# A change to a kernel

A Trainium2 kernel in Tile. Each change is traced through the code before it is run; then its result is given, and at the end why.

## The inputs

From the reference program:

~~~python
D_MODEL = 1024
BATCH = 1
SEQ = 512
DEPTH = 2
HEAD_DIM = 128
N_MEM_TOK = 256
MEM_HEADS = 4
MEM_W = MEM_HEADS * HEAD_DIM
A_GROUPS = ((128, 1), (512, 4), (2048, 16))
N_A_GROUPS = len(A_GROUPS)
A_HEADS = 8
A_W = A_HEADS * HEAD_DIM
B_Q_HEADS = 8
B_KV_HEADS = 2
B_GROUP = B_Q_HEADS // B_KV_HEADS
B_W = B_Q_HEADS * HEAD_DIM
B_KV_W = B_KV_HEADS * HEAD_DIM
MIX_W = A_W
BRANCH_W = MIX_W + MEM_W
IN_A = 3 * N_A_GROUPS * A_W + MEM_W + BRANCH_W
IN_B = B_W + 2 * B_KV_W + MEM_W + BRANCH_W
ROPE_THETA = 500000.0
ROT_DIM_A = HEAD_DIM // 4
AXIAL_THETA = 10000.0
GRID_W = 64
Q_BLOCK = 128
EPS = 1e-6
N_A = (DEPTH + 1) // 2
N_B = DEPTH // 2
kernel_name = 'hybrid_dilated_axial_gqa_encoder'
_drawn_inputs = setup_inputs
def setup_inputs(seed: int = 0) -> dict:
    key = jax.random.key(seed)
    ks = jax.random.split(key, 16)
    nrm = jax.random.normal
    f32 = jnp.float32
    return {
        'x': nrm(ks[0], (BATCH, SEQ, D_MODEL), f32),
        'mem': nrm(ks[1], (BATCH, N_MEM_TOK, D_MODEL), f32),
        'norm_g': 1.0 + 0.01 * nrm(ks[2], (DEPTH, D_MODEL), f32),
        'mem_norm_g': 1.0 + 0.01 * nrm(ks[3], (DEPTH, D_MODEL), f32),
        'w_mem_kv': nrm(ks[4], (DEPTH, D_MODEL, 2 * MEM_W), f32) * D_MODEL ** -0.5,
        'mem_qn_g': 1.0 + 0.01 * nrm(ks[5], (DEPTH, HEAD_DIM), f32),
        'mem_kn_g': 1.0 + 0.01 * nrm(ks[6], (DEPTH, HEAD_DIM), f32),
        'w_out': nrm(ks[7], (DEPTH, BRANCH_W, D_MODEL), f32) * BRANCH_W ** -0.5,
        'w_in_a': nrm(ks[8], (N_A, D_MODEL, IN_A), f32) * D_MODEL ** -0.5,
        'qn_a': 1.0 + 0.01 * nrm(ks[9], (N_A, N_A_GROUPS, HEAD_DIM), f32),
        'kn_a': 1.0 + 0.01 * nrm(ks[10], (N_A, N_A_GROUPS, HEAD_DIM), f32),
        'w_in_b': nrm(ks[11], (N_B, D_MODEL, IN_B), f32) * D_MODEL ** -0.5,
        'qn_b': 1.0 + 0.01 * nrm(ks[12], (N_B, HEAD_DIM), f32),
        'kn_b': 1.0 + 0.01 * nrm(ks[13], (N_B, HEAD_DIM), f32),
    }
def setup_inputs(seed=0):
    import zlib
    import numpy as np
    out = dict(_drawn_inputs(seed))
    spreads = {}
    factors = {'norm_g': 8.0,
     'mem_norm_g': 8.0,
     'mem_qn_g': 8.0,
     'mem_kn_g': 8.0,
     'qn_a': 8.0,
     'kn_a': 8.0,
     'qn_b': 8.0,
     'kn_b': 8.0}
    for name, (base, spread) in spreads.items():
        noise = np.random.default_rng([zlib.crc32(name.encode()), seed]).standard_normal(out[name].shape)
        drawn = base * np.exp(spread * noise) if base else spread * noise
        out[name] = __import__('jax').numpy.asarray(drawn.astype(out[name].dtype))
    for name, factor in factors.items():
        out[name] = (out[name] * factor).astype(out[name].dtype)
    return out
~~~

## The kernel

This version passes the check below. Parts that the changes do not touch are left out, as marked.

~~~python
import math
from contextlib import ExitStack
import numpy as np
import concourse.bass as bass
import concourse.tile as tile
from concourse import mybir
from concourse._compat import with_exitstack
F32 = mybir.dt.float32
F32R = mybir.dt.float32r
AF = mybir.ActivationFunctionType
ALU = mybir.AluOpType
AX = mybir.AxisListType
PSUM = bass.MemoryType.PSUM
DRAM = bass.MemoryType.DRAM
D, S, NM = 1024, 512, 256
EPS = 1e-6
QS = 128 ** -0.5
TCKW = {}
Y_POOL, Y2 = ("S4", "S3", "22"), 0
NBIG, NM4, NS2, SCRATCH = 7, 23, 13, 2048
RING, LEAD = 4, 2
LO_POOL, XW, BOTH = {"W1b": ("22",)}, (1, 2, 0, 5), False
BULK, ACTIVE, MEM_AT, SET_AT, WARM, MEM_B, PREP_Y, ACC_AT, PREP_B, HALF, SC_POOL, SET_B = 2, 2, 3, 15, 1, 12, 1, 4, 1, {"a": 3, "b": 3, "o": 0}, False, 11
MEM_STEP = 1, 1
MEM_D = 4
PD, W_EARLY = (1, 2, 1, 1), True
EO = 1, 2, 1, 1, 1
YB = (1, 2, 1)
G_POOL = ((), (0, 1))
Y = [3, 2, 2, 2, 3, 2, 2, 1, 1, 1]
A_ORDER = "01234567mab"
PLAN = ["W2"] + ["T2"] * 2 + ["W1", "W2s"] + ["W2" if c.isdigit() else "W1" for c in A_ORDER[1:]] + ["W2"] + ["O1"] * 2 + ["T2b"] * 2 + ["W1b"] * 7 + ["W2b"] + ["O1"] * 2
KEEP = {"T2": 6, "T2b": 4, "O1": 4, "W1": 8, "W2": 9, "W2s": 8, "W1b": 5, "W2b": 8}
class Driver:
    def __init__(self):
        self.slot = 0
        self.urgent = []
        self.bulk = []
        self.after = []
        self.first = []
    def spawn(self, gen, delay=0):
        self.urgent.append([self.slot + delay, gen])
    def later(self, gen, delay=0):
        self.bulk.append([self.slot + delay, gen])
    def late(self, f):
        self.after.append(f)
    def soon(self, f):
        self.first.append(f)
    def _begin(self):
        first, self.first = self.first, []
        for f in first:
            f()
    def _step(self, q, t):
        try:
            t[0] = self.slot + max(1, next(t[1]))
        except StopIteration:
            q.remove(t)
    def tick(self, bulk=None):
        self.slot += 1
        self._begin()
        for t in list(self.urgent):
            if t[0] <= self.slot:
                self._step(self.urgent, t)
        n = bulk or BULK
        for t in self.bulk[:ACTIVE]:
            if n and t[0] <= self.slot:
                self._step(self.bulk, t)
                n -= 1
        for f in self.after:
            f()
        self.after = []
    def half(self):
        self._begin()
        for t in self.bulk[:1]:
            if t[0] <= self.slot + 1:
                self._step(self.bulk, t)
        for f in self.after:
            f()
        self.after = []
    def drain(self):
        while self.urgent or self.bulk or self.first:
            self.tick(ACTIVE)
@with_exitstack
def trunk_kernel(ctx: ExitStack, tc: tile.TileContext, x, mem, wall, norm_g, mem_norm_g, gcol,
                 qn_a, kn_a, qn_b, kn_b, ident_d, mask_d, tab_a, tab_b, out):
    nc = tc.nc
    V, A, G, T = nc.vector, nc.scalar, nc.gpsimd, nc.tensor
    pool = ctx.enter_context(tc.tile_pool(name="pool", bufs=1))
    small = ctx.enter_context(tc.tile_pool(name="small", bufs=6))
    psum = ctx.enter_context(tc.tile_pool(name="psum", bufs=4, space=PSUM))
    dram = ctx.enter_context(tc.tile_pool(name="dram", bufs=4, space=DRAM))
    ctx.enter_context(tc.manual_schedule())
    drv = Driver()
    def big(dt=F32, name="big"):
        return pool.tile([128, 2048], dt, tag="big", name=name, bufs=NBIG)
    def m4(dt=F32, name="m4"):
        return pool.tile([128, 1024], dt, tag="m4", name=name, bufs=NM4)
    def s2(dt=F32, name="s2"):
        return pool.tile([128, 512], dt, tag="s2", name=name, bufs=NS2)
    def pj(name="pj"):
        return psum.tile([128, 512], F32, tag="pj", name=name, bufs=4)
    def at(name="at"):
        return psum.tile([128, 512], F32, tag="at", name=name, bufs=4)
    def sm(n, name):
        return small.tile([128, n], F32, tag="sm%d" % n, name=name)
    def split(hi, lo, src, act=True):
        if act:
            A.copy(hi, src)
        else:
            V.tensor_copy(hi, src)
        V.tensor_tensor(lo, src, hi.bitcast(F32), ALU.subtract)
    def mm3(o, lh, ll, rh, rl, start, stop):
        T.matmul(o, lh, rh, start=start, stop=False, skip_group_check=True)
        T.matmul(o, lh, rl, start=False, stop=False, skip_group_check=True)
        T.matmul(o, ll, rh, start=False, stop=stop, skip_group_check=True)
    ORDER = ("21", "11", "T1", "T2", "22", "T3", "T4")
    SUMS = {"T1": ("12", "11", None), "T2": ("22", "T1", "T1"), "T3": ("22", "12", "12"), "T4": ("21", "T2", "21")}
    GROUPS = {"T2": (2, 2), "T2b": (2, 2), "O1": (1, 4)}
    class Weights:
        def __init__(self):
            self.items, self.last, self.need, self.allocs, self.sums = [], [], [], [], []
            d = g = 0
            for c, kind in enumerate(PLAN):
                base = len(self.items)
                if kind in GROUPS:
                    units, nb = GROUPS[kind]
                    for u in range(units):
                        for x in (2 * u, 2 * u + 1):
                            self.items.append((c, "P", x))
                            self.last.append(g + (u + 1) * nb - 1)
                            self.allocs.append(((c, "P", x), d, kind))
                            d += 1
                        self.need += [base + 2 * u + 2] * nb
                    g += units * nb
                else:
                    n = 1 if kind in ("W1", "W1b") else 2
                    for i, k in enumerate(ORDER):
                        for x in range(n):
                            self.items.append((c, k, x))
                            self.last.append(g)
                            self.need.append(len(self.items))
                            g += 1
                    a = []
                    for k in ("21", "11", "12", "22"):
                        for x in range(n):
                            a.append(((c, k, x), d, kind))
                            d += 1
                    if n == 2:
                        a.insert(6, ((c, "T1", 0), None, kind))
                        a.insert(8, ((c, "T1", 1), None, kind))
                    else:
                        a += [((c, k, 0), None, kind) for k in ("T1", "T2")]
                    self.allocs += a
                    for k in ("T1", "T2", "T3", "T4"):
                        for x in range(n):
                            s, t, o = SUMS[k]
# ... lines 157 to 177 left out
        def use(self, key):
            r = self.root.get(key, key)
            self.users[r] -= 1
            if not self.users[r]:
                self.live -= 1
        def alloc(self):
            key, d, kind = self.allocs.pop(0)
            self.live += 1
            self.tile[key] = m4(name="wl")
            self.at[key] = self.g
            return key, d
        def dma(self, most=9):
            while self.allocs and self.allocs[0][1] is not None and self.live < KEEP[self.allocs[0][2]] and most:
                most -= 1
                key, d = self.alloc()
                nc.sync.dma_start(self.tile[key], wall[d])
        def ripe(self, key, force):
            return key in self.tile and (force or self.g - self.at[key] >= (LEAD if key[1][0] != "T" else 1))
        def sum(self, force=False, want=None):
            for n, (key, s, t, o) in enumerate(self.sums[:12]):
                if want and key != want:
                    continue
                if not (self.ripe(s, force) and self.ripe(t, force)):
                    continue
                if o is None and (self.allocs[0][0] != key or self.live >= KEEP[self.allocs[0][2]]):
                    continue
                if o in self.is_item and o not in self.lo_done:
                    continue
                if key[1] == "T3" and (key[0], "T1", key[2]) not in self.at:
                    continue
                if o is None:
# ... lines 209 to 215 left out
                self.sums.pop(n)
                return True
            return False
        def hi(self, force=False):
            i = self.n_hi
            if i >= len(self.items) or not self.ripe(self.items[i], force):
                return False
            if i >= RING and self.last[i - RING] > self.g:
                return False
            self.n_hi += 1
            wh = pool.tile([128, 1024], F32R, tag="wh", name="wh", bufs=RING)
            wo = pool.tile([128, 1024], F32R, tag="wo", name="wo", bufs=RING)
            A.copy(wh, self.tile[self.items[i]])
            self.hi_at.append(self.g)
            self.op.append((wh, wo))
            return True
        def lo(self):
            i = self.n_lo
            self.n_lo += 1
            wh, wo = self.op[i]
            (G if self.items[i][1] in LO_POOL.get(PLAN[self.items[i][0]], "") else V).tensor_tensor(wo, self.tile[self.items[i]], wh.bitcast(F32), ALU.subtract)
            self.lo_done.add(self.items[i])
            self.use(self.items[i])
        def ready(self, n):
            while self.n_lo < n:
                if self.n_hi == self.n_lo:
                    key = self.items[self.n_hi]
                    if key not in self.tile:
                        self.dma()
                    if key not in self.tile:
                        assert self.sum(True, key), (self.g, key)
                    assert self.hi(True), (self.g, key)
                self.lo()
        def advance(self):
            self.g += 1
            if self.n_lo < self.n_hi and self.hi_at[self.n_lo] < self.g:
                self.lo()
            self.sum()
            self.hi()
            self.dma()
            if self.g + 1 < len(self.need):
                self.ready(self.need[self.g + 1])
        def take(self):
            assert self.n_lo > self.taken, (self.g, self.taken)
            self.taken += 1
            return self.op[self.taken - 1]
    W = Weights()
    def chunk(units, nb, group, evac):
        ps = [None] * nb
        for u in range(units):
            w = []
            for h, l in (W.take(), W.take()):
                w += [(h[:, k * 512:(k + 1) * 512], l[:, k * 512:(k + 1) * 512]) for k in range(2)]
            for b in range(nb):
                if u == 0:
                    ps[b] = pj()
                group(w, u, b, ps[b])
                W.advance()
                if u == units - 1:
                    drv.spawn(evac(b, ps[b]), 2)
                drv.tick()
    n_half = [0]
    PRODUCTS = (("12", 0, True), ("11", 1, True), ("S1", 0, True), ("S2", 1, False), ("S4", 0, False), ("S3", 1, False), ("22", 0, True))
    def s_chunk(n, act, ev, tokens=True, pre=None, half=False):
        units, per = n // 256, 1024 // n
        bank, snap = [None, None], {}
        def keep(name, u, b):
            t = snap[name, u] = s2(name="sn")
            A.copy(t, b)
            yield 1
            if name == "s3":
                c = snap["s5", u]
                G.tensor_tensor(c, t, c, ALU.add)
                yield 2
                yield from ev("22", u, c)
        def add(q, name, u, b):
            t = snap[name, u]
            V.tensor_tensor(t, b, t, ALU.add)
            yield 1
            yield from ev(q, u, t)
        after = ((keep, "z"), (add, "11", "z"), (keep, "s5"), (keep, "s2"), (add, "12", "s2"), (keep, "s3"), (add, "21", "s3"))
        for i, (a, s, fresh) in enumerate(PRODUCTS):
            while a not in act:
                drv.tick()
            if fresh:
                bank[s] = [pj() for _ in range(units)]
            for x in range(units):
                wh, wo = [t.rearrange("p (k c) -> p k c", c=n) for t in W.take()]
                ah, al = act[a][:, 0], act[a][:, 1]
                for b in range(2):
                    if pre and i == x == 0 and b:
                        pre()
                    if half and b:
                        n_half[0] += 1
                        if n_half[0] % half == 0:
                            drv.half()
                    o = bank[s][b] if units == 2 else bank[s][0][:, b * 256:(b + 1) * 256]
                    bs = slice(b * 128, (b + 1) * 128)
                    for k in range(per):
                        kk = x * per + k
                        st, sp = fresh and kk == 0 and (units == 2 or b == 0), kk == 3
                        if tokens:
                            mm3(o, ah[:, kk, bs], al[:, kk, bs], wh[:, k], wo[:, k], st, sp)
                        else:
                            mm3(o, wh[:, k, bs], wo[:, k, bs], ah[:, kk], al[:, kk], st, sp)
                W.advance()
                if x == units - 1:
                    f, *arg = after[i]
                    for u in range(units):
                        d = 2 if f is keep else 2 + u + (units == 1 and i == 6)
                        drv.spawn(f(*arg, u, bank[s][u]), d)
                drv.tick()
    def rstd_of(ss, n):
        r = sm(n, "rstd")
        e = sm(n, "mse")
        G.tensor_scalar(e, ss, EPS, None, ALU.add)
        G.tensor_tensor(r, e, half[:, 0:n], ALU.pow)
        return r
    ident = pool.tile([128, 128], F32, name="ident")
    gc = pool.tile([128, 10], F32, name="gc")
    gk = pool.tile([128, 3], F32, name="gk")
    tabs = pool.tile([128, 2048], F32, tag="tabs", name="tabs", bufs=1)
    mask = tabs[:, 0:512]
    ropeA = tabs[:, 512:2048].rearrange("p (c b s e) -> p c b s e", c=2, b=4, s=6)
    half = pool.tile([128, 8], F32, name="half")
    ones = pool.tile([1, 128], F32, name="ones")
    V.memset(half, -0.5)
    V.memset(ones, 1.0)
    A.activation(small.tile([128, 1], F32, tag="sm1", name="warm"), half[:, 0:1], AF.Exp)
    class Act:
        def __init__(self, n):
            per = 1024 // n
            self.tiles = [[m4(F32R, "act").rearrange("p (k t) -> p k t", k=per) for _ in range(8 // per)] for _ in range(2)]
            self.part = [[t[:, k] for t in ts for k in range(per)] for ts in self.tiles]
            self.per = per
        def block(self, part, j, cs):
            return self.tiles[part][4 * j // self.per][:, 4 * j % self.per:4 * j % self.per + 4, cs]
    def norm_1(xb, both=False):
        ss = sm(2, "ss")
        for j in range(2):
            jk = s2(name="sq")
            if both and j:
                V.tensor_tensor_reduce(jk, xb[j], xb[j], 1.0 / 1024.0, 0.0, ALU.mult, ALU.add, ss[:, j:j + 1])
            else:
                A.activation(jk, xb[j], AF.Square, scale=1.0 / 32.0, accum_out=ss[:, j:j + 1])
        r, e = sm(1, "rstd"), sm(1, "mse")
        G.tensor_tensor(e, ss[:, 0:1], ss[:, 1:2], ALU.add)
        return rstd_of(e, 1)
    def norm_2(xb, r, row, js=(0, 1)):
        for j in js:
            V.scalar_tensor_tensor(xb[j], xb[j], r, row[j], ALU.mult, ALU.mult)
    def turn4(src, hi, lo, mid=None):
        p = at("xT")
        for k in range(4):
            T.transpose(p[:, k * 128:(k + 1) * 128], src[:, k * 128:(k + 1) * 128], ident)
        if mid:
            mid()
        split(hi, lo, p.rearrange("p (k t) -> p k t", k=4))
    def norm_3(xb, dst, c0, j):
        cs = slice(c0, c0 + 128)
        turn4(xb[j], dst.block(0, j, cs), dst.block(1, j, cs))
    def nat(b):
        return lambda act, p, k: act.part[p][k][:, b * 128:(b + 1) * 128]
    NAT = [nat(b) for b in range(4)]
    def proj_t(act, sels, evac):
        def group(w, u, b, p):
            for k in range(4):
                kk = 4 * u + k
                mm3(p, sels[b](act, 0, kk), sels[b](act, 1, kk), w[k][0], w[k][1], kk == 0, kk == 7)
        chunk(2, len(sels), group, evac)
    def put_h(H, k, c, src, *mid):
        if k not in H:
            H[k] = big(F32R, "h" + k).rearrange("p (a k t) -> p a k t", a=2, k=4)
        cs = slice(c * 128, (c + 1) * 128)
        turn4(src, H[k][:, 0, :, cs], H[k][:, 1, :, cs], *mid)
    def sum_h(low):
        s1 = s2(name="xs1")
        V.tensor_tensor(s1, low[0], low[1], ALU.add)
        return s1
    def sums_h(H, top, low, c, s1, sums):
        (a11, a12), a21 = top, low[0]
        s2_, s4 = s2(name="xs2"), s2(name="xs4")
        put_h(H, "S1", c, s1)
        V.tensor_tensor(s2_, s1, a11, ALU.subtract)
        G.tensor_tensor(a21, a11, a21, ALU.subtract)
        G.tensor_tensor(s4, a12, s2_, ALU.subtract)
        sums.append((s2_, s4, a21, low[1]))
    def rest_h(H, sums, d=1):
        for i, k in enumerate(("S2", "S4", "S3", "22")):
            for c in range(2):
                put_h(H, k, c, sums[c][i])
            yield d
    def head_sq(p, n=4):
        ss = sm(n, "hss")
        for j in range(n):
            jk = small.tile([128, 128], F32, tag="junk", name="junk", bufs=2)
            A.activation(jk, p[:, j * 128:(j + 1) * 128], AF.Square, scale=QS, accum_out=ss[:, j:j + 1])
        return rstd_of(ss, n)
    def head_mul(p, r, n=4, dst=None):
        xn = (s2(name="xn") if dst is None else dst).rearrange("p (a b) -> p a b", a=4)
        V.tensor_tensor(xn[:, 0:n], p.rearrange("p (a b) -> p a b", a=4)[:, 0:n],
                        r[:, 0:n, None].to_broadcast([128, n, 128]), ALU.mult)
        return xn
    def transpose4(xn, n=4):
        p = at("qT")
        for j in range(n):
            T.transpose(p[:, j * 128:(j + 1) * 128], xn[:, j, :], ident)
        return p.rearrange("p (a b) -> p a b", a=4)
    gq_m = [gc[:, 6 + i:7 + i] for i in range(2)]
    gk_m = [gc[:, 8 + i:9 + i] for i in range(2)]
    def halves(t):
        return [t[:, 0:512], t[:, 512:1024]]
    def row_load(name, src):
        t = m4(name="row")
        nc.sync.dma_start(t, src.to_broadcast([128, D]))
        rows[name] = halves(t)
    def row_bank(name, times=1):
        r = [at("row") for _ in range(2)]
        for j in (1, 0):
            for _ in range(times):
                T.matmul(r[j], ones, rows[name][j][0:1, :], start=True, stop=True)
        return r
    Ms = {}
    def mem_norm(layer):
        row_load("m", mem_norm_g[layer:layer + 1, :])
        t = [m4(name="m") for _ in range(2)]
        for b in range(2):
            nc.sync.dma_start(t[b], mem[b * 128:(b + 1) * 128])
        t = [halves(v) for v in t]
        yield MEM_D
        n = [norm_1(t[0])]
        yield 1
        n.append(norm_1(t[1]))
        norm_2(t[0], n[0], rows["m"])
        yield 1
        norm_2(t[1], n[1], rows["m"])
        M = Act(NM)
        for b in range(2):
            for j in range(2):
                norm_3(t[b], M, b * 128, j)
            yield 1
        Ms[layer] = M
    def put_norm(q, gain, hi, lo):
        drv.late(lambda: A.activation(hi, q, AF.Copy, scale=gain))
        drv.soon(lambda: V.scalar_tensor_tensor(lo, q, gain, hi.bitcast(F32), ALU.mult, ALU.subtract))
        yield 1
    def mem_kv(layer, M):
        kt_ = [m4(F32R, "kmT").rearrange("p (h t) -> p h t", h=4) for _ in range(2)]
        vt_ = [m4(F32R, "vm").rearrange("p (b e) -> p b e", b=2) for _ in range(2)]
        def ev_k(b, p):
            r = head_sq(p)
            yield 1
            xn = head_mul(p, r)
            yield 1
            q = transpose4(xn)
            cs = slice(b * 128, (b + 1) * 128)
            yield from put_norm(q, gk_m[layer], kt_[0][:, :, cs], kt_[1][:, :, cs])
        def ev_v(b, p):
            A.copy(vt_[0][:, b], p)
            yield 1
            V.tensor_tensor(vt_[1][:, b], p, vt_[0][:, b].bitcast(F32), ALU.subtract)
        proj_t(M, NAT[:2], ev_k)
        proj_t(M, NAT[:2], ev_v)
        return kt_, vt_
    def pipeline(n, *stages, ready=None, step=1):
        last = max(k for k, _, _ in stages)
        for t in range(n + last):
            while ready and t < n and not ready(t):
                yield 1
            for k, f, late in stages:
                if 0 <= t - k < n:
                    if late:
                        drv.late(lambda f=f, i=t - k: f(i))
                    else:
                        f(t - k)
            yield step
    def mem_attn(qm, km, vm, put, step):
        sc, pr, pts, tp, oo = {}, {}, {}, {}, {}
        def score(i):
            h, b2 = divmod(i, 2)
            sp = sc[i] = at("sm").rearrange("p (b k) -> p b k", b=2)
            for j in range(2):
                cs = slice((2 * b2 + j) * 128, (2 * b2 + j + 1) * 128)
                mm3(sp[:, j, :], qm[h // 2][0][:, h % 2, cs], qm[h // 2][1][:, h % 2, cs], km[0][:, h, :], km[1][:, h, :], True, True)
        def top(i):
            pr[i] = (sm(2, "nmm"), sm(2, "denm"), s2(name="pm").rearrange("p (b k) -> p b k", b=2))
            V.tensor_reduce(pr[i][0], sc[i], axis=AX.X, op=ALU.max, negate=True)
        def exps(i):
            nm, den, pp = pr[i]
            sp = sc.pop(i)
            for j in range(2):
                A.activation(pp[:, j], sp[:, j], AF.Exp, bias=nm[:, j:j + 1], accum_out=den[:, j:j + 1])
        def scale(i):
            _, den, pp = pr[i]
            rd = sm(2, "rdm")
            V.reciprocal(rd, den)
            for j in range(2):
                V.tensor_scalar(pp[:, j], pp[:, j], rd[:, j:j + 1], 0.5, ALU.mult, ALU.mult)
        def turn(i):
            pp = pr.pop(i)[2]
            pt2 = m4(F32R, "pmT").rearrange("p (a k q) -> p a k q", a=2, k=2)
            pts[i] = [pt2[:, 0], pt2[:, 1]]
            pt = tp[i] = at("pmt").rearrange("p (k q) -> p k q", k=2)
            for k in range(2):
                for j in range(2):
                    T.transpose(pt[:, k, j * 128:(j + 1) * 128], pp[:, j, k * 128:(k + 1) * 128], ident)
        def hi(i):
            A.copy(pts[i][0], tp[i])
        def lo(i):
            V.tensor_tensor(pts[i][1], tp.pop(i), pts[i][0].bitcast(F32), ALU.subtract)
        def pv(i):
            h, b2 = divmod(i, 2)
            p = pts.pop(i)
            if b2 == 0:
                oo[h] = at("om")
            for k in range(2):
                hs = slice(h * 128, (h + 1) * 128)
                mm3(oo[h][:, b2 * 256:b2 * 256 + 256], vm[0][:, k, hs], vm[1][:, k, hs], p[0][:, k], p[1][:, k],
                    k == 0, k == 1)
        def out_(i):
            h, b2 = divmod(i, 2)
            if b2:
                os = put(h)
                A.copy(os, oo.pop(h))
                put(h, os)
        yield from pipeline(8, (0, score, 0), (4, pv, 0), (3, turn, 0), (2, scale, 0), (1, exps, 0),
                            (0, top, 1), (3, hi, 1), (3, lo, 1), (4, out_, 1), step=step)
    def out_rest(ys, acc, done, evac):
        for n in range(2):
            def group(w, u, b, p):
                cs = slice(b * 128, (b + 1) * 128)
                while any(y is None for y in ys):
                    drv.tick()
                for k in range(4):
                    mm3(p, ys[k][0][:, cs], ys[k][1][:, cs], w[k][0], w[k][1], k == 0, k == 3)
            def ev(b, p, n=n):
                V.tensor_tensor(acc[b][n], p, acc[b][n], ALU.add)
                yield 1
                while (n, b) not in done:
                    yield 1
                yield from evac(n, b, acc[b])
            chunk(1, 4, group, ev)
    def gates(od, o_done, on_pool):
        ys, yf, y_done, YW = [None] * 4, [None, None], set(), {}
        def gate(H, first, g, half=False):
# ... lines 561 to 563 left out
            def ev(q, u, t):
                i, j = int(q[0]) - 1, int(q[1]) - 1
                h0, ts = first + 2 * j, slice(i * 256, (i + 1) * 256)
                def load():
                    o = s2(name="og")
                    nc.sync.dma_start(o.rearrange("p (h t) -> p h t", h=2), od[h0:h0 + 2, :, ts].rearrange("h p t -> p h t"))
                    return o
# ... lines 571 to 573 left out
                yield 1
                V.scalar_tensor_tensor(t, th, 1.0, t, ALU.add, ALU.mult)
                yield 1
                if not o:
                    while not {h0, h0 + 1} <= o_done:
                        yield 1
                    o = load()
                    yield 1
                E = G if g in on_pool else V
                if g < 2:
                    E.tensor_tensor(yf[g][j][:, i * 512:(i + 1) * 512], t, o, ALU.mult)
                    y_done.add((g, i, j))
                    return
                E.tensor_tensor(t, t, o, ALU.mult)
                yield 1
                tv = t.rearrange("p (h t) -> p h t", h=2)
                A.copy(yt[j][0][:, :, ts], tv)
                yield 1
                V.tensor_tensor(yt[j][1][:, :, ts], tv, yt[j][0][:, :, ts].bitcast(F32), ALU.subtract)
                y_done.add((g, i, j))
                if {(2, 0, j), (2, 1, j)} <= y_done:
                    for k in range(2):
                        ys[2 * j + k] = (yt[j][0][:, k], yt[j][1][:, k])
            s_chunk(256, H, ev, tokens=False, half=half)
        def prep_y():
            def wait(*gi):
                while not {(g, i, j) for g, i in gi for j in range(2)} <= y_done:
                    yield 1
            def put(k, src):
                t = big(F32R, "y" + k)
                for j in range(2):
                    js = slice(j * 512, (j + 1) * 512)
                    lo = t[:, 1024 + j * 512:1024 + (j + 1) * 512]
                    A.copy(t[:, js], src[j])
                    (G if k in Y_POOL else V).tensor_tensor(lo, src[j], t[:, js].bitcast(F32), ALU.subtract)
                YW[k] = t.rearrange("p (a k t) -> p a k t", a=2, k=4)
            while None in yf:
                yield 1
            a11, a21, a12, a22 = [[yf[g][j][:, i * 512:(i + 1) * 512] for j in range(2)] for g in range(2) for i in range(2)]
            yield from wait((1, 0))
            put("12", a12)
            yield 1
            yield from wait((0, 0))
            put("11", a11)
            yield 1
            yield from wait((0, 1), (1, 1))
            s1 = [s2(name="ys") for _ in range(2)]
            s2_ = [s2(name="ys") for _ in range(2)]
            for j in range(2):
                V.tensor_tensor(s1[j], a21[j], a22[j], ALU.add)
            for j in range(2):
                (V if Y2 == 0 else G).tensor_tensor(s2_[j], s1[j], a11[j], ALU.subtract)
            yield 1
            put("S1", s1)
            yield 1
            put("S2", s2_)
            for j in range(2):
                G.tensor_tensor(a12[j], a12[j], s2_[j], ALU.subtract)
            for j in range(2):
                G.tensor_tensor(a21[j], a11[j], a21[j], ALU.subtract)
            yield 1
            for k, src in (("S4", a12), ("S3", a21), ("22", a22)):
                put(k, src)
                yield 1
        return gate, prep_y, YW, ys
    def out_proj(YW, ys, src, evac, tiles, half=False):
        acc, done = {}, set()
        def load():
            for i in range(2):
                for u, t in enumerate(tiles()):
                    nc.sync.dma_start(t, src[2 * i + u])
                    acc[2 * i + u] = halves(t)
                yield 2
        def ev(q, u, t):
            b, n = 2 * (int(q[0]) - 1) + u, int(q[1]) - 1
            while b not in acc:
                yield 1
            V.tensor_tensor(acc[b][n], t, acc[b][n], ALU.add)
            done.add((n, b))
        drv.spawn(load(), ACC_AT)
        s_chunk(512, YW, ev, half=half)
        out_rest(ys, acc, done, evac)
    xv = x.rearrange("(p c) d -> c p d", c=4)
    xt = [m4(name="x") for _ in range(4)]
    rows = {}
    nc.scalar.dma_start(ident, ident_d)
    row0 = m4(name="row0")[0:1, :]
    nc.sync.dma_start(row0, norm_g[0:1, :])
    rows["x0"] = halves(row0)
    for c, n in enumerate(XW):
        nc.sync.dma_start(xt[c], xv[c])
        W.dma(n)
    tabA = s2(name="tabA")[:, 0:256].rearrange("p (b c d) -> p b c d", b=2, c=4)
    grA = s2(name="grA")[:, 0:192].rearrange("p (s c) -> p s c", s=6)
    nc.sync.dma_start(gc, gcol)
    nc.sync.dma_start(mask, mask_d)
    nc.sync.dma_start(tabA, tab_a.rearrange("p (b c d) -> p b c d", b=2, c=4))
    nc.sync.dma_start(grA[:, 0:3], qn_a[0:1, :, 0:32].to_broadcast([128, 3, 32]))
    nc.sync.dma_start(grA[:, 3:6], kn_a[0:1, :, 0:32].to_broadcast([128, 3, 32]))
    H, H2 = {}, {}
    xb = [halves(t) for t in xt]
    nst = {}
    def prep():
        s1, sums = [], []
        for c in range(2):
            norm_2(xb[2 + c], nst[2 + c], first)
            s1.append(sum_h(xb[2 + c]))
        for c in range(2):
            yield PD[1 + c]
            sums_h(H, xb[c], xb[2 + c], c, s1[c], sums)
        yield PD[3]
        yield from rest_h(H, sums)
    def setup():
        V.tensor_tensor(gk, gc[:, 0:3], gc[:, 3:6], ALU.mult)
        V.tensor_scalar(gk, gk, QS, None, ALU.mult)
        V.tensor_scalar(gc[:, 6:8], gc[:, 6:8], QS, None, ALU.mult)
        V.memset(gk[0:32, :], 1.0)
        V.tensor_scalar(grA[:, 0:3], grA[:, 0:3], QS, None, ALU.mult)
        yield 1
        for cs_ in range(2):
            G.tensor_tensor(ropeA[:, cs_], tabA[:, cs_, :, None, :].to_broadcast([128, 4, 6, 32]),
                            grA[:, None].to_broadcast([128, 4, 6, 32]), ALU.mult)
            yield 1
    first = row_bank("x0", WARM)
    nst[0] = norm_1(xb[0], True)
    W.hi(True)
    norm_2(xb[0], nst[0], first, (1,))
    def mid():
        W.lo()
        nst[1] = norm_1(xb[1], BOTH)
    put_h(H, "12", 0, xb[0][1], mid)
    if W_EARLY:
        W.hi(True)
    norm_2(xb[1], nst[1], first, (1,))
    norm_2(xb[0], nst[0], first, (0,))
    norm_2(xb[1], nst[1], first, (0,))
    def second():
        put_h(H, "12", 1, xb[1][1])
        if not W_EARLY:
            W.hi(True)
        put_h(H, "11", 0, xb[0][0])
        nst[2] = norm_1(xb[2], BOTH)
        W.lo()
        put_h(H, "11", 1, xb[1][0])
        W.hi(True)
        nst[3] = norm_1(xb[3], BOTH)
    drv.spawn(prep(), PD[0])
    drv.spawn(setup(), SET_AT)
    v0d = dram.tile([S, D], F32, name="v0d", bufs=1)
    v0w = v0d.rearrange("(p c) d -> c p d", c=4)
    def ev_v0(q, u, t):
        i, j = int(q[0]) - 1, int(q[1]) - 1
        nc.sync.dma_start(v0w[2 * i + u][:, j * 512:(j + 1) * 512], t)
        yield 1
    drv.spawn(mem_norm(0), MEM_AT)
    s_chunk(512, H, ev_v0, pre=second)
    km, vm = mem_kv(0, Ms[0])
    od = dram.tile([12, 128, S], F32, name="od", bufs=1)
    o_done = set()
    def put_od(i, t=None):
        if t is None:
            return s2(name="o")
        nc.sync.dma_start(od[i], t)
        o_done.add(i)
    qm = [[m4(F32R, "qm").rearrange("p (h t) -> p h t", h=2) for _ in range(2)] for _ in range(2)]
    seen = [0]
    def ev_qm(q, u, t):
        i, j = int(q[0]) - 1, int(q[1]) - 1
        r = head_sq(t)
        yield 1
        head_mul(t, r, dst=t)
        yield 1
        p = at("qT")
        for n in range(4):
            T.transpose(p[:, n * 128:(n + 1) * 128], t[:, (n % 2 * 2 + n // 2) * 128:(n % 2 * 2 + n // 2 + 1) * 128], ident)
        p = p.rearrange("p (h t) -> p h t", h=2)
        hi, lo = [v[:, :, i * 256:(i + 1) * 256] for v in qm[j]]
        yield from put_norm(p, gq_m[0], hi, lo)
        seen[0] += 1
    s_chunk(256, H, ev_qm)
    def mem_a():
        while seen[0] < 4:
            yield 1
        yield from mem_attn(qm, km, vm, lambda h, t=None: put_od(8 + h, t), MEM_STEP[0])
    drv.later(mem_a())
    def head_chunk(h):
        qk0 = m4(name="qk0").rearrange("p (a t) -> p a t", a=2)
        qs = m4(name="qs").rearrange("p (a t) -> p a t", a=2)
        ks = m4(name="ks").rearrange("p (a t) -> p a t", a=2)
        v12 = m4(name="v12").rearrange("p (b a e) -> p b a e", b=4, a=2)
        n_done = [0]
        def ev(q, u, t):
            i, j = int(q[0]) - 1, int(q[1]) - 1
            b = 2 * i + u
            n, s0 = (2, 4) if j else (4, 0)
            r = head_sq(t, n)
            if j:
                A.copy(v12[:, b], t[:, 256:512].rearrange("p (a e) -> p a e", a=2))
            yield Y[0]
            xn = head_mul(t, r, n, dst=t)
            ta = small.tile([128, 4, 32], F32, tag="ta", name="ta", bufs=2)
            tb_ = small.tile([128, 4, 32], F32, tag="tb", name="tb", bufs=2)
            G.tensor_tensor(ta[:, 0:n], xn[:, 0:n, 0:32], ropeA[:, 0, b, s0:s0 + n], ALU.mult)
            G.tensor_tensor(tb_[:, 0:n], xn[:, 0:n, 0:32], ropeA[:, 1, b, s0:s0 + n], ALU.mult)
            yield Y[1]
            V.tensor_tensor(xn[:, 0:n, 0:16], ta[:, 0:n, 0:16], tb_[:, 0:n, 16:32], ALU.subtract)
            V.tensor_tensor(xn[:, 0:n, 16:32], ta[:, 0:n, 16:32], tb_[:, 0:n, 0:16], ALU.add)
            yield Y[2]
            p = transpose4(xn, n)
            cs = slice(b * 128, (b + 1) * 128)
            def put():
                if j:
                    A.activation(ks[:, 0, cs], p[:, 0], AF.Copy, scale=gk[:, 1:2])
                    V.tensor_scalar(ks[:, 1, cs], p[:, 1], gk[:, 2:3], None, ALU.mult)
                else:
                    A.copy(qs[:, :, cs], p[:, 1:3])
                    A.copy(qk0[:, 0].rearrange("p (a c) -> p c a", c=4)[:, b], p[:, 0])
                    V.tensor_scalar(qk0[:, 1].rearrange("p (a c) -> p c a", c=4)[:, b], p[:, 3], gk[:, 0:1], None, ALU.mult)
                n_done[0] += 1
            drv.late(put)
        s_chunk(512, H, ev)
        return qk0, qs, ks, v12, n_done
    MB = 3.0e38
    def attn_a(h, qk0, qs, ks, v12, n_done):
        while n_done[0] < 8:
            yield 1
        st = small.tile([128, 2, 2, 4], F32, tag="st", name="st", bufs=2)
        prob = [m4(name="p").rearrange("p (b k) -> p b k", b=4) for _ in range(2)]
        todo = []
        def exps():
            for o, b, c0, c1 in todo:
                A.activation(prob[o][:, b, c0:c1], prob[o][:, b, c0:c1], AF.Exp, bias=st[:, o, 0, b:b + 1],
                             scale=-1.0, accum_out=st[:, o, 1, b:b + 1])
            todo.clear()
        v0 = s2(name="v0").rearrange("p (b e) -> p b e", b=4)
        hs = slice(h * 128, (h + 1) * 128)
        nc.sync.dma_start(v0[:, 1:4], v0d[64:448, hs].rearrange("(b p) e -> p b e", p=128))
        nc.sync.dma_start(v0[0:64, 0], v0d[448:512, hs])
        nc.sync.dma_start(v0[64:128, 0], v0d[0:64, hs])
        G.memset(prob[0][:, 0, 0:64], 0.0)
        G.memset(prob[0][:, 3, 192:256], 0.0)
        for o in range(2):
            new = []
            for b2 in range(2):
                sp = at("sa").rearrange("p (b k) -> p b k", b=2)
                mine = []
                for i in range(2):
                    b = 2 * b2 + i
                    cs = slice(b * 128, (b + 1) * 128)
                    if o == 0:
                        lo, hi = max(0, 128 * b - 64), min(S, 128 * b + 192)
                        c0 = lo - (128 * b - 64)
                        c1 = c0 + hi - lo
                        T.matmul(sp[:, i, c0:c1], qk0[:, 0, cs], qk0[:, 1, lo:hi], start=True, stop=True, skip_group_check=True)
                    else:
                        c0, c1 = 0, 256
                        for gg in range(2):
                            T.matmul(sp[:, i, gg * 128:(gg + 1) * 128], qs[:, gg, cs], ks[:, gg, cs],
                                     start=True, stop=True, skip_group_check=True)
                    mine.append((o, b, c0, c1))
                def top(mine=mine, sp=sp):
                    for i, (o, b, c0, c1) in enumerate(mine):
                        V.tensor_tensor_reduce(prob[o][:, b, c0:c1], sp[:, i, c0:c1], mask[:, o * 256 + c0:o * 256 + c1],
                                               -1.0, MB, ALU.add, ALU.min, st[:, o, 0, b:b + 1])
# ... lines 838 to 845 left out
        ds = dram.tile([S, 2, 2], F32, name="ds")
        nat_v = ds.rearrange("(b p) o s -> p b o s", b=4)
        str_v = ds.rearrange("(p b) o s -> p b o s", b=4)
        stp = small.tile([128, 2, 4, 2], F32, tag="stp", name="stp", bufs=2)
        oth = small.tile([128, 2, 4, 2], F32, tag="oth", name="oth", bufs=2)
# ... lines 851 to 862 left out
        d = small.tile([128, 2, 8], F32, tag="d", name="d", bufs=2)
        V.tensor_tensor(d[:, 0], nm, own[:, :, 0], ALU.subtract)
        V.tensor_tensor(d[:, 1], nm, oth_[:, :, 0], ALU.subtract)
        e = small.tile([128, 2, 8], F32, tag="e", name="e", bufs=2)
        A.activation(e, d, AF.Exp)
        yield Y[5]
        w = small.tile([128, 2, 8], F32, tag="w", name="w", bufs=2)
# ... lines 870 to 875 left out
        c = small.tile([128, 2, 4], F32, tag="c", name="c", bufs=2)
# ... lines 877 to 880 left out
        def scale(o):
            for b in range(4):
                c0, c1 = (64 if o == 0 and b == 0 else 0), (192 if o == 0 and b == 3 else 256)
                V.tensor_scalar(prob[o][:, b, c0:c1], prob[o][:, b, c0:c1], c[:, o, b:b + 1], 0.5, ALU.mult, ALU.mult)
        def turn(o):
            pts[o] = m4(name="pT").rearrange("p (k t) -> p k t", k=2)
            for k in range(2):
                pt = at("pt")
                for b in range(4):
                    T.transpose(pt[:, b * 128:(b + 1) * 128], prob[o][:, b, k * 128:(k + 1) * 128], ident)
                drv.late(lambda pt=pt, k=k: A.copy(pts[o][:, k], pt) if k == 0 else V.tensor_copy(pts[o][:, k], pt))
        def pv(o):
            oo = at("oo")
            for b in range(4):
                cs = slice(b * 128, (b + 1) * 128)
                for k in range(2):
                    lhs = v0[:, (b + k) % 4] if o == 0 else v12[:, b, k]
                    T.matmul(oo[:, cs], lhs, pts[o][:, k, cs], start=(k == 0), stop=(k == 1), skip_group_check=True)
            def comb():
                if o:
                    A.copy(rs, oo)
                else:
                    V.tensor_tensor(rs.rearrange("p (b a) -> p b a", b=4), oo.rearrange("p (a b) -> p b a", b=4),
                                    rs.rearrange("p (b a) -> p b a", b=4), ALU.add)
# ... lines 905 to 925 left out
    x1d = dram.tile([4, 128, D], F32, name="x1d", bufs=1)
    row_load("x1", norm_g[1:2, :])
    x1b, sums_b = {}, []
    def ev_o(n, b, x1):
        if n:
# ... lines 931 to 937 left out
            if b < 2:
                put_h(H2, "12", b, x1[1])
                put_h(H2, "11", b, x1[0])
            else:
                s1 = sum_h(x1)
# ... lines 943 to 949 left out
    ropeB = pool.tile([128, 2048], F32, tag="tabs", name="tabs", bufs=1).rearrange("p (a c b e) -> p a c b e", a=2, c=2, b=4)
# ... lines 951 to 955 left out
    def setup_b():
        V.tensor_scalar(grB[:, 0], grB[:, 0], QS, None, ALU.mult)
        for qk in range(2):
            for cs_ in range(2):
                G.tensor_tensor(ropeB[:, qk, cs_].rearrange("p b (h e) -> p b h e", h=2),
                                tb_raw[:, cs_, :, None, :].to_broadcast([128, 4, 2, 64]),
                                grB[:, qk].rearrange("p (h e) -> p h e", h=2)[:, None].to_broadcast([128, 4, 2, 64]), ALU.mult)
        yield 1
    drv.spawn(setup_b(), SET_B)
    od_b = dram.tile([12, 128, S], F32, name="odb", bufs=1)
    o_done_b = set()
    def put_ob(i, t=None):
        if t is None:
            return s2(name="o")
        nc.sync.dma_start(od_b[i], t)
        o_done_b.add(i)
    def turn_h(t):
        p = at("qT")
        for n in range(4):
            m = n % 2 * 2 + n // 2
            T.transpose(p[:, n * 128:(n + 1) * 128], t[:, m * 128:(m + 1) * 128], ident)
        return p.rearrange("p (h t) -> p h t", h=2)
# ... lines 978 to 980 left out
    def ev_qmb(q, u, t):
        i, j = int(q[0]) - 1, int(q[1]) - 1
        r = head_sq(t)
        yield 1
        head_mul(t, r, dst=t)
        yield 1
        p = turn_h(t)
        hi, lo = [v[:, :, i * 256:(i + 1) * 256] for v in qm_b[j]]
        yield from put_norm(p, gq_m[1], hi, lo)
        seen_b[0] += 1
    s_chunk(256, H2, ev_qmb)
    def mem_b():
        while seen_b[0] < 4:
            yield 1
        yield from mem_attn(qm_b, km, vm, lambda h, t=None: put_ob(8 + h, t), MEM_STEP[1])
    drv.later(mem_b())
    def rope_b(t, qk, i):
        def v(x):
            return x.rearrange("p (b h e) -> p b h e", b=2, h=2)
        ta, sb = s2(name="ta"), s2(name="sb")
        V.tensor_tensor(v(ta), v(t), ropeB[:, qk, 0, 2 * i:2 * i + 2, None, :].to_broadcast([128, 2, 2, 128]), ALU.mult)
        G.tensor_tensor(v(sb), v(t), ropeB[:, qk, 1, 2 * i:2 * i + 2, None, :].to_broadcast([128, 2, 2, 128]), ALU.mult)
        yield YB[1]
        x, ta, sb = [y.rearrange("p (a e) -> p a e", a=4) for y in (t, ta, sb)]
        V.tensor_tensor(x[:, :, 0:64], ta[:, :, 0:64], sb[:, :, 64:128], ALU.subtract)
        V.tensor_tensor(x[:, :, 64:128], ta[:, :, 64:128], sb[:, :, 0:64], ALU.add)
        yield YB[2]
    def ev_rot(t, qk, i, hi, lo):
        r = head_sq(t)
        yield YB[0]
        head_mul(t, r, dst=t)
        yield from rope_b(t, qk, i)
        p = turn_h(t)
        drv.late(lambda: A.copy(hi, p))
        drv.soon(lambda: V.tensor_tensor(lo, p, hi.bitcast(F32), ALU.subtract))
        yield 1
# ... lines 1017 to 1019 left out
    def ev_kv(q, u, t):
        i, j = int(q[0]) - 1, int(q[1]) - 1
        if j:
            hi, lo = [v[:, 2 * i:2 * i + 2] for v in vb]
            tv = t.rearrange("p (b e) -> p b e", b=2)
            A.copy(hi, tv)
            yield 1
            V.tensor_tensor(lo, tv, hi.bitcast(F32), ALU.subtract)
        else:
            yield from ev_rot(t, 1, i, *[v[:, :, i * 256:(i + 1) * 256] for v in kbT])
        n_rot[0] += 1
    s_chunk(256, H2, ev_kv, half=HALF.get("kv"))
    qs_b = []
    def attn_b():
        sc, pr, pts, tp, rs, oo = {}, {}, {}, {}, {}, {}
        def score(i):
            h, b = divmod(i, 4)
            qh, ql = qs_b[h // 4]
            cs = slice(b * 128, (b + 1) * 128)
            sc[i] = at("sb")
            mm3(sc[i], qh[h % 4 // 2][:, h % 2, cs], ql[h % 4 // 2][:, h % 2, cs], kbT[0][:, h // 4], kbT[1][:, h // 4], True, True)
        def top(i):
            pr[i] = sm(1, "nmb"), sm(1, "denb"), s2(name="pb")
            V.tensor_reduce(pr[i][0], sc[i], axis=AX.X, op=ALU.max, negate=True)
        def exps(i):
            nm, den, pp = pr[i]
            A.activation(pp, sc.pop(i), AF.Exp, bias=nm, accum_out=den)
        def scale(i):
            _, den, pp = pr[i]
            rd = sm(1, "rdb")
            V.reciprocal(rd, den)
            (G if SC_POOL else V).tensor_scalar(pp, pp, rd, 0.5, ALU.mult, ALU.mult)
        def turn(i):
            b2, j = divmod(i, 2)
            pp = pr.pop(i)[2]
            if j == 0:
                pts[b2] = [m4(F32R, "pbT").rearrange("p (k q) -> p k q", k=4) for _ in range(2)]
            tp[i] = at("ptb").rearrange("p (k q) -> p k q", k=4)
            for k in range(4):
                T.transpose(tp[i][:, k, :], pp[:, k * 128:(k + 1) * 128], ident)
        def hi(i):
            b2, j = divmod(i, 2)
            A.copy(pts[b2][0][:, :, j * 128:(j + 1) * 128], tp[i])
        def lo(i):
            b2, j = divmod(i, 2)
            qs = slice(j * 128, (j + 1) * 128)
            V.tensor_tensor(pts[b2][1][:, :, qs], tp.pop(i), pts[b2][0][:, :, qs].bitcast(F32), ALU.subtract)
        def pv(i):
            h, b = divmod(i, 4)
            if b % 2:
                pT = pts.pop(i // 2)
                o = oo[i] = at("ob")[:, 0:256]
                es = slice(h // 4 * 128, h // 4 * 128 + 128)
                for k in range(4):
                    mm3(o, vb[0][:, k, es], vb[1][:, k, es], pT[0][:, k], pT[1][:, k], k == 0, k == 3)
        def out_(i):
            h, b = divmod(i, 4)
            if b == 1:
                rs[h] = put_ob(h)
            if b % 2:
                A.copy(rs[h][:, (b - 1) * 128:(b + 1) * 128], oo.pop(i))
            if b == 3:
                put_ob(h, rs[h])
# ... lines 1083 to 1087 left out
        def ev_q(q, u, t, qh=qh, ql=ql):
            i, j = int(q[0]) - 1, int(q[1]) - 1
            yield from ev_rot(t, 0, i, *[v[j][:, :, i * 256:(i + 1) * 256] for v in (qh, ql)])
            n_rot[0] += 1
# ... lines 1092 to 1101 left out
    def ev_o2(n, b, o):
        nc.scalar.dma_start(ov[b][:, n * 512:(n + 1) * 512], o[n])
        yield 1
    def acc_b():
        t = big(name="acc")
        return t[:, 0:1024], t[:, 1024:2048]
    out_proj(YW, ys, x1d, ev_o2, acc_b, HALF.get("o"))
    drv.drain()
def _pieces(w):
    k = w.shape[0]
    return w.reshape(k // 256, 2, 128, 512).transpose(0, 2, 1, 3).reshape(k // 256, 128, 1024)
def _quarters(w):
    n = w.shape[1] // 2
    return [w[r * 512:(r + 1) * 512, c * n:(c + 1) * n].reshape(n // 256, 1024 // n, 128, n).transpose(0, 2, 1, 3).reshape(-1, 128, 1024)
            for r, c in ((1, 0), (0, 0), (0, 1), (1, 1))]
# ... lines 1117 to 1119 left out
    def cols(w, *starts, n=512):
        out.append(_pieces(np.concatenate([w[:, s:s + n] for s in starts], axis=1)))
    def w_o(w):
        out.extend(_quarters(np.concatenate([w[1024:1536], w[0:512]], axis=0)))
        cols(w[512:1024], 0)
        cols(w[512:1024], 512)
# ... lines 1126 to 1144 left out
    def inv(dim, theta):
        e = -np.arange(0, dim, 2, dtype=np.float32) / np.float32(dim)
        return (np.float64(theta) ** e.astype(np.float64)).astype(np.float32)
# ... lines 1148 to 1164 left out
def _arrays(inputs):
    f = {k: np.asarray(v) for k, v in inputs.items()}
    ident, mask, tab_a, tab_b = _constants()
    gcol = np.stack([f["qn_a"][0, 0], f["qn_a"][0, 1], f["qn_a"][0, 2], f["kn_a"][0, 0], f["kn_a"][0, 1], f["kn_a"][0, 2],
                     f["mem_qn_g"][0], f["mem_qn_g"][1], f["mem_kn_g"][0], f["mem_kn_g"][1]], axis=1)
    return {
        "x": f["x"][0], "mem": f["mem"][0],
        "wall": _weights(f["w_in_a"], f["w_in_b"], f["w_mem_kv"], f["w_out"]),
        "norm_g": f["norm_g"], "mem_norm_g": f["mem_norm_g"], "gcol": np.ascontiguousarray(gcol),
        "qn_a": f["qn_a"], "kn_a": f["kn_a"], "qn_b": f["qn_b"], "kn_b": f["kn_b"],
        "ident": ident, "mask": mask, "tab_a": tab_a, "tab_b": tab_b,
    }
def kernel(**inputs):
    import concourse.bacc as _bacc
    from concourse.bass_utils import run_bass_kernel_spmd as _run
    nc = _bacc.Bacc("TRN2", target_bir_lowering=False, num_devices=1, dynamic_dma_scratch_size=SCRATCH)
    arrays, args = {}, []
    for name, a in _arrays(inputs).items():
        a = np.ascontiguousarray(a)
        arrays[f"in_{name}_dram"] = a
        args.append(nc.dram_tensor(f"in_{name}_dram", a.shape, mybir.dt.from_np(a.dtype), kind="ExternalInput").ap())
    args.append(nc.dram_tensor("out_0_dram", (S, D), F32, kind="ExternalOutput").ap())
# ... lines 1187 to 1191 left out
~~~

## The check

Each version is built for the chip and then run in the instruction-level simulator with its race detector on. The run must end, and the outputs must be finite and agree with the reference within bounds. A version can fail by a data race, a semaphore race, a deadlock, NaN or inf, wrong values, a read of memory that it has not written, or a refusal by the build. The simulator fills memory that was never written with NaN and refuses most reads of bytes that still belong to an earlier tile. Tile gives a tile its slot at its first write; tiles of one tag take their slots in the order in which the code first writes them, while other ready work may be reordered; a deadlock over slots is found when the kernel is built.

## Change 1, to the kernel above

~~~diff
--- before.py
+++ after.py
@@ -383,11 +383,14 @@
                 kk = 4 * u + k
                 mm3(p, sels[b](act, 0, kk), sels[b](act, 1, kk), w[k][0], w[k][1], kk == 0, kk == 7)
         chunk(2, len(sels), group, evac)
-    def put_h(H, k, c, src, *mid):
-        if k not in H:
-            H[k] = big(F32R, "h" + k).rearrange("p (a k t) -> p a k t", a=2, k=4)
+    part = {}
+    def put_h(H, k, c, src, mid=None, early=False):
+        if c == 0:
+            part[k] = big(F32R, "h" + k).rearrange("p (a k t) -> p a k t", a=2, k=4)
+        if c or early:
+            H[k] = part[k]
         cs = slice(c * 128, (c + 1) * 128)
-        turn4(src, H[k][:, 0, :, cs], H[k][:, 1, :, cs], *mid)
+        turn4(src, part[k][:, 0, :, cs], part[k][:, 1, :, cs], mid)
     def sum_h(low):
         s1 = s2(name="xs1")
         V.tensor_tensor(s1, low[0], low[1], ALU.add)
@@ -701,7 +704,7 @@
     def mid():
         W.lo()
         nst[1] = norm_1(xb[1], BOTH)
-    put_h(H, "12", 0, xb[0][1], mid)
+    put_h(H, "12", 0, xb[0][1], mid, True)
     if W_EARLY:
         W.hi(True)
     norm_2(xb[1], nst[1], first, (1,))
~~~

### Trace

1. Hunks in order.
 - Hunk 1, new dict `part` at kernel scope: holds views of `big` tiles (tag "big", 7 slots), keyed by product name only.
 - Hunk 1, `put_h`: the tile is made when `c == 0` instead of when `k not in H`; `H[k]` is set only when `c or early`; the turn writes `part[k][:, 0/1, :, cs]`; `*mid` becomes `mid=None`, passed on positionally.
 - Hunk 2, the first call for "12" becomes `put_h(H, "12", 0, xb[0][1], mid, True)`.
 - No PSUM bank, shape, tag or engine instruction is named anew. The "at" bank and the two split writes in `turn4` keep their text.

2. What depends on `H[k]` being present? `s_chunk` has `while a not in act: drv.tick()`, then `ah, al = act[a][:, 0], act[a][:, 1]`. So the change moves the Python moment at which this loop ends. Because the kernel is under `tc.manual_schedule()`, a changed number of ticks would change the emitted order, and a loop that never ends would be a build-time hang. Both must be checked per key.

3. First chunk, key "12". The early call sets `part["12"]` and, through `early`, `H["12"]`, so the loop ends at once. In `s_chunk(512, H, ev_v0, pre=second)` with i=0, x=0, b=0, the matmuls read columns 0:128, written by that early call. At b=1, `pre()` runs `second` before its matmuls, and `put_h(H, "12", 1, xb[1][1])` writes columns 128:256 of `part["12"]`, which is the same tile. `H["12"]` is rebound to the same view, and `ah`, taken earlier, still points into it. Without the flag the loop would have ticked past the point where `second` runs; the flag closes that.

4. Does the call of `mid` still work? Before, `*mid` gave `turn4` zero or one extra argument. Now `mid` is None or the function, and `turn4` tests `if mid:`. `mid()` runs `W.lo()` and `norm_1(xb[1], BOTH)` between the transposes and the split, as before. The other printed calls pass four positional arguments.

5. Key "11", layer 0. `second` puts c=0, then c=1, both inside the first product. At c=0 `part["11"]` is created, and at c=1 `H["11"]` is set. Product i=1 begins two ticks later, so it finds the key. The slot order stays "12", "11", as these are still the first writes in that order.

6. Key "S1", layer 0, by slot numbers. `drv.spawn(prep(), PD[0])` with PD = (1, 2, 1, 1) fires at slot 1 (both `norm_2`, `sum_h`), then yields 2: slot 3 runs `sums_h` c=0; it yields 1: slot 4 runs c=1; it yields 1: slot 5 starts `rest_h`. The chunk has `units` = 2, so "12" takes ticks 1 and 2, and "11" ticks 3 and 4. The S1 loop is tested after tick 4. Before the change the key appeared at slot 3; now at slot 4. Both are in time, so zero extra ticks occur and the program order is unchanged.

7. Keys "S2", "S4", "S3", "22". `rest_h` puts c=0 and c=1 in one inner loop with no yield between: `for c in range(2): put_h(H, k, c, sums[c][i])`. Publishing at c=1 falls in the same step as c=0, at slots 5, 6, 7 and 8. The chunk needs S2 after tick 6, S4 after 8, S3 after 10 and "22" after 12. No tick changes, and slot demand remains seven "big" tiles against NBIG = 7.

8. `part` is shared by H and H2 under the same names; can one overwrite the other while half filled? All of H's c=1 puts finish by slot 8 of the first chunk. H2's first put comes from `ev_o`, after layer 0's output projection. When `part["12"]` is replaced for H2, `H["12"]` still holds the old view in its own dict. What matters instead is that for H2 the c=0 put precedes the c=1 put; otherwise c=1 would write H's old tile.

9. Order of c for H2. In `out_rest`, `chunk(1, 4, group, ev)` spawns `evac(b, ps[b])` at consecutive slots: with b=0 spawned at slot t, b=1 is at t+1, each with delay 2. The add runs at t+2 and t+3, and `evac` one tick later unless `while (n, b) not in done` holds it. For n=1 the `done` entries for b=0 and 1 come from q "12" (i=4), u=0 before u=1 by the delay `2 + u`. All of these come earlier than the n=1 chunk. So b=0 enters `ev_o` at about t+3 and b=1 at t+4. Lines 931 to 937 are partly left out, so their yields cannot be read; the printed branch then does `put_h(H2, "12", b, x1[1])` and "11" with b as c. "12" c=0, "11" c=0, "12" c=1, "11" c=1 interleave harmlessly because `part` is keyed by product.

10. H2's "S1": `sums_h` receives c from lines 943 to 949, which are left out; `rest_h` fixes the two indices at 0 and 1, and b=2 comes one tick before b=3 by the same spawn order. The call itself cannot be read.

11. Could the delayed publication alter ticks at an H2 wait? The consumer is `s_chunk(256, H2, ...)`, with `units` = 1 and no `half` in the first call. For one product both b=0 and b=1 matmuls are issued with no tick between, reading columns 0:128 and 128:256. If the old loop had ended with only c=0 written, the b=1 matmuls would have been emitted before their operand was written, and the stale-tile refusal would have stopped that version. Since that version gives right values, c=1 was already emitted when each old loop ended. The new loop therefore ends at the same tick. Where a schedule could separate the two, the new condition only waits longer and is the stricter one.

12. Could the longer wait hang? A hang needs the c=1 put to depend on progress of the waiting chunk. `drv.tick()` steps every due urgent generator, and the printed waits of `ev` in `out_rest` (`(n, b) in done`) are met before the chunk ends. From step 11, no added wait is taken at all.

13. Name and lifetime checks. `part` as a parameter in `Act.block` and as the attribute `self.part` are separate bindings. No printed kernel-scope line rebinds `part`. The dict keeps Python references to tiles, as H already did; slot release follows accessors, which are unchanged. The `split` pair in `turn4` still has the ScalarE write followed by a VectorE read of the same region; Tile's tracking orders it, since the Trainium skill gives no order between engines without a semaphore.

14. Weighing: every printed path yields the same instruction stream as before. The riskiest access is the b=1 matmul read of `H["12"]` columns 128:256 in the first chunk, closed by `pre()` running `put_h(H, "12", 1, xb[1][1])` ahead of it, with the `True` flag letting the chunk start. The remaining doubt is the unprinted H2 call in lines 943 to 949. The forecast is that the version passes.

Verdict before the run: it passes the check (chance of passing: 95 in 100).

### Result

The version passed the check.

## Why change 1 passed

A near version read memory that it had not written, or went out of bounds:

~~~text
RuntimeError: Attempt to read data for sbuf tensor hS1_272 (id: 70) accessed memory that's uninitialized
~~~

From that version to this one:

~~~diff
--- before.py
+++ after.py
@@ -24,5 +24,5 @@
 MEM_STEP = 1, 1
 MEM_D = 4
-PD, W_EARLY = (1, 2, 2, 2), True
+PD, W_EARLY = (1, 2, 1, 1), True
 EO = 1, 2, 1, 1, 1
 YB = (1, 2, 1)
@@ -384,9 +384,12 @@
                 mm3(p, sels[b](act, 0, kk), sels[b](act, 1, kk), w[k][0], w[k][1], kk == 0, kk == 7)
         chunk(2, len(sels), group, evac)
-    def put_h(H, k, c, src, *mid):
-        if k not in H:
-            H[k] = big(F32R, "h" + k).rearrange("p (a k t) -> p a k t", a=2, k=4)
+    part = {}
+    def put_h(H, k, c, src, mid=None, early=False):
+        if c == 0:
+            part[k] = big(F32R, "h" + k).rearrange("p (a k t) -> p a k t", a=2, k=4)
+        if c or early:
+            H[k] = part[k]
         cs = slice(c * 128, (c + 1) * 128)
-        turn4(src, H[k][:, 0, :, cs], H[k][:, 1, :, cs], *mid)
+        turn4(src, part[k][:, 0, :, cs], part[k][:, 1, :, cs], mid)
     def sum_h(low):
         s1 = s2(name="xs1")
@@ -702,5 +705,5 @@
         W.lo()
         nst[1] = norm_1(xb[1], BOTH)
-    put_h(H, "12", 0, xb[0][1], mid)
+    put_h(H, "12", 0, xb[0][1], mid, True)
     if W_EARLY:
         W.hi(True)
~~~

The easiest break is the third product of the first chunk. `s_chunk` waits only on `while a not in act`, then emits the matmuls of both column halves with no tick between them. The rule, from the code, is that the wait must not find a key while a half is still unwritten, unless that half is written before the matmuls that read it. Now `if c or early:` publishes at c=1, and `True` exempts "12", whose second half `pre()` writes before the b=1 matmuls.

The near version published at c=0 and had PD = (1, 2, 2, 2). By the printed lines, `prep` starts at slot 1, S1's c=0 put falls at slot 3 and its c=1 put at slot 5. "12" and "11" take four ticks, so the S1 loop found the key after tick 4, and the b=1 matmuls were emitted before columns 128:256 were written. The message names `hS1_272` as uninitialized, which fits; the exact reading instruction is only likely.

Here PD = (1, 2, 1, 1) puts c=1 at slot 4. That timing alone is enough and already protected the kernel before this change; the publication rule adds a second closure. The rule with the slower PD: not run.

On a chip. No chip run of this version is shown, and a pass in the simulator leaves that open.

The trace in hindsight. The forecast was right. Step 6 decided it: S1's c=0 at slot 3, c=1 at slot 4, the test after tick 4; recounted, these hold, as do slots 5 to 8 in step 7.

Step 3 is false in "would have ticked past the point where `second` runs": `second` is called only by `pre()` inside the product, after the wait, and is the only writer of "12" c=1 for H. Without the flag the first tick of that wait would step `prep` at slot 1, which reads `nst[2]` before `second` has set it, so the build would stop with a KeyError, and nothing could end the wait.

Steps 9, 10 and 11 rest partly on left-out lines of `ev_o`; step 11 also infers from the earlier version's pass. The result settles the doubt in step 10 about the H2 "S1" call for this run.

To carry over. When a dict key tells a consumer that a tile is ready, check that the last partial write is emitted before the matmuls that read it, counting slots for each key, and that no writer that must run before the key is set sits behind the same wait.
